# Prologue reorder: first weight blocks split later, two of the low halves moved from GpSimd to VectorE

A Trainium2 kernel in raw Bass, reviewed for correctness before it was run.

## The reference

~~~python
import math
import jax, jax.numpy as jnp
from jax import lax
import numpy as np
D_MODEL = 1024
BATCH = 1
SEQ = 2048
DEPTH = 1
DEC_BATCH = 8
DEC_SEQ = 1
PAST_LEN = 2048
PAGE_SIZE = 128
HEAD_DIM_A = 64
N_HEADS_A = D_MODEL // 128
N_KV_A = N_HEADS_A // 4
GROUP_A = N_HEADS_A // N_KV_A
WIDTH_A = N_HEADS_A * HEAD_DIM_A
WINDOW = 128
BLOCK_Q = 128
ROT_DIM = HEAD_DIM_A // 4
ROPE_THETA = 500000.0
HEAD_DIM_B = 128
N_HEADS_B = D_MODEL // 256
WIDTH_B = N_HEADS_B * HEAD_DIM_B
CHUNK_B = 64
EPS = 1e-6
PROJ_SIZES = [WIDTH_A, N_KV_A * HEAD_DIM_A, N_KV_A * HEAD_DIM_A, WIDTH_A,
              WIDTH_B, WIDTH_B, WIDTH_B, WIDTH_B]
D_IN = sum(PROJ_SIZES)
SPLIT_POINTS = [int(s) for s in np.cumsum(PROJ_SIZES)[:-1]]
kernel_name = 'hybrid_swa_sink_hgrn2_gated_merge_adaln_step'
def rms_norm(x, g):
    xf = x.astype(jnp.float32)
    y = xf * lax.rsqrt(jnp.mean(xf * xf, axis=-1, keepdims=True) + EPS)
    return (y * g.astype(jnp.float32)).astype(x.dtype)
def rope_partial(x, pos0):
    T = x.shape[1]
    pos = (pos0 + jnp.arange(T)).astype(jnp.float32)
    inv = jnp.power(ROPE_THETA, -jnp.arange(0, ROT_DIM, 2, dtype=jnp.float32) / ROT_DIM)
    ang = pos[:, None] * inv[None, :]
    cos = jnp.cos(ang)[None, :, None, :]
    sin = jnp.sin(ang)[None, :, None, :]
    xr = x[..., :ROT_DIM].astype(jnp.float32)
    x1, x2 = xr[..., :ROT_DIM // 2], xr[..., ROT_DIM // 2:]
    rot = jnp.concatenate([x1 * cos - x2 * sin, x2 * cos + x1 * sin], axis=-1).astype(x.dtype)
    return jnp.concatenate([rot, x[..., ROT_DIM:]], axis=-1)
def window_attention(q, k_all, v_all, pos0, sinks):
    B, T, H, d = q.shape
    blk = math.gcd(T, BLOCK_Q)
    nb = T // blk
    span = WINDOW + blk
    idx = (jnp.arange(nb) * blk)[:, None] + jnp.arange(span)[None, :]
    kb = k_all[:, idx]
    vb = v_all[:, idx]
    qb = q.reshape(B, nb, blk, N_KV_A, GROUP_A, d)
    s = jnp.einsum('bnikgd,bnjkd->bnkgij', qb, kb).astype(jnp.float32) * (d ** -0.5)
    tq = pos0 + jnp.arange(T).reshape(nb, blk)
    tk = pos0 - WINDOW + idx
    rel = tq[:, :, None] - tk[:, None, :]
    valid = (rel >= 0) & (rel < WINDOW) & (tk[:, None, :] >= 0)
    s = jnp.where(valid[None, :, None, None], s, -jnp.inf)
    sink = sinks.astype(jnp.float32).reshape(N_KV_A, GROUP_A)[None, None, :, :, None, None]
    m = jnp.maximum(jnp.max(s, axis=-1, keepdims=True), sink)
    p = jnp.exp(s - m)
    p = p / (jnp.sum(p, axis=-1, keepdims=True) + jnp.exp(sink - m))
    o = jnp.einsum('bnkgij,bnjkd->bnikgd', p.astype(v_all.dtype), vb)
    return o.reshape(B, T, H * d)
def hgrn2_chunked(q, log_f, k, v, s0):
    B, T, H, DK = q.shape
    C = math.gcd(T, CHUNK_B)
    n = T // C
    to_chunks = lambda a: a.reshape(B, n, C, H, a.shape[-1]).swapaxes(0, 1)
    xs = (to_chunks(q), to_chunks(log_f), to_chunks(k), to_chunks(v))
    causal = jnp.tril(jnp.ones((C, C), dtype=bool))
    def step(S, inp):
        qc, gc, kc, vc = inp
        L = jnp.cumsum(gc, axis=1)
        o_inter = jnp.einsum('bchk,bhkv->bchv', qc * jnp.exp(L), S)
        diff = L[:, :, None] - L[:, None, :]
        decay = jnp.exp(jnp.where(causal[None, :, :, None, None], diff, -jnp.inf))
        A = jnp.einsum('bihk,bjhk,bijhk->bhij', qc, kc, decay)
        o_intra = jnp.einsum('bhij,bjhv->bihv', A, vc)
        Lc = L[:, -1]
        S_new = jnp.exp(Lc)[..., None] * S + jnp.einsum(
            'bjhk,bjhv->bhkv', kc * jnp.exp(Lc[:, None] - L), vc)
        return S_new, o_inter + o_intra
    s_fin, o = lax.scan(step, s0, xs)
    o = o.swapaxes(0, 1).reshape(B, T, H, v.shape[-1])
    return o, s_fin
def mixer_layer(x, c, k_buf, v_buf, s0, pos0, lb, w_ada, b_ada, norm_g, w_in,
                q_norm_g, k_norm_g, sinks, o_norm_g, w_merge, b_merge,
                w_proj_a, w_proj_b, w_out):
    B, T, _ = x.shape
    mod = c @ w_ada + b_ada
    shift, scale, gate = jnp.split(mod[:, None, :], 3, axis=-1)
    h = rms_norm(x, norm_g) * (1 + scale) + shift
    proj = h @ w_in
    qa, ka, va, za, qb, fb, ib, zb = jnp.split(proj, SPLIT_POINTS, axis=-1)
    qa = rope_partial(rms_norm(qa.reshape(B, T, N_HEADS_A, HEAD_DIM_A), q_norm_g), pos0)
    ka = rope_partial(rms_norm(ka.reshape(B, T, N_KV_A, HEAD_DIM_A), k_norm_g), pos0)
    va = va.reshape(B, T, N_KV_A, HEAD_DIM_A)
    k_all = jnp.concatenate([k_buf.astype(ka.dtype), ka], axis=1)
    v_all = jnp.concatenate([v_buf.astype(va.dtype), va], axis=1)
    ya = window_attention(qa, k_all, v_all, pos0, sinks) * jax.nn.silu(za)
    zf = fb.reshape(B, T, N_HEADS_B, HEAD_DIM_B).astype(jnp.float32)
    lbh = lb.reshape(N_HEADS_B, HEAD_DIM_B)
    log_f = jnp.log(lbh + (1 - lbh) * jax.nn.sigmoid(zf))
    k_in = (1 - lbh) * jax.nn.sigmoid(-zf)
    o, s_new = hgrn2_chunked(qb.reshape(B, T, N_HEADS_B, HEAD_DIM_B).astype(jnp.float32), log_f, k_in,
                             ib.reshape(B, T, N_HEADS_B, HEAD_DIM_B).astype(jnp.float32),
                             s0.astype(jnp.float32))
    yb = rms_norm(o, o_norm_g).astype(x.dtype).reshape(B, T, WIDTH_B) * jax.nn.silu(zb)
    g_a, g_b = jnp.split(jax.nn.sigmoid(h @ w_merge + b_merge), 2, axis=-1)
    y = g_a * (ya @ w_proj_a) + g_b * (yb @ w_proj_b)
    out = x + gate * (y @ w_out)
    return out, k_all[:, -WINDOW:], v_all[:, -WINDOW:], s_new.astype(x.dtype)
def setup_inputs(seed: int = 0) -> dict:
    key = jax.random.key(seed)
    ks = jax.random.split(key, 24)
    f32 = jnp.float32
    nrm = lambda k, shape, s: jax.random.normal(k, shape, f32) * s
    D = D_MODEL
    return {
        'x_prompt': nrm(ks[0], (BATCH, SEQ, D), 1.0),
        'x_sample': nrm(ks[1], (DEC_BATCH, DEC_SEQ, D), 1.0),
        'cache_win_k': nrm(ks[2], (DEPTH, DEC_BATCH, WINDOW, N_KV_A, HEAD_DIM_A), 1.0),
        'cache_win_v': nrm(ks[3], (DEPTH, DEC_BATCH, WINDOW, N_KV_A, HEAD_DIM_A), 1.0),
        'state_hgrn': nrm(ks[4], (DEPTH, DEC_BATCH, N_HEADS_B, HEAD_DIM_B, HEAD_DIM_B), 0.3),
        'c_prompt': nrm(ks[5], (BATCH, D), 1.0),
        'c_sample': nrm(ks[6], (DEC_BATCH, D), 1.0),
        'w_ada': nrm(ks[7], (DEPTH, D, 3 * D), 0.5 * D ** -0.5),
        'b_ada': nrm(ks[8], (DEPTH, 3 * D), 0.02),
        'norm_g': 1.0 + nrm(ks[9], (DEPTH, D), 0.05),
        'w_in': nrm(ks[10], (DEPTH, D, D_IN), D ** -0.5),
        'q_norm_g': 1.0 + nrm(ks[11], (DEPTH, HEAD_DIM_A), 0.05),
        'k_norm_g': 1.0 + nrm(ks[12], (DEPTH, HEAD_DIM_A), 0.05),
        'sinks': nrm(ks[13], (DEPTH, N_HEADS_A), 0.5),
        'lb_logits': nrm(ks[14], (DEPTH + 1, WIDTH_B), 0.5),
        'o_norm_g': 1.0 + nrm(ks[15], (DEPTH, HEAD_DIM_B), 0.05),
        'w_merge': nrm(ks[16], (DEPTH, D, 2 * D), D ** -0.5),
        'b_merge': nrm(ks[17], (DEPTH, 2 * D), 0.1),
        'w_proj_a': nrm(ks[18], (DEPTH, WIDTH_A, D), WIDTH_A ** -0.5),
        'w_proj_b': nrm(ks[19], (DEPTH, WIDTH_B, D), WIDTH_B ** -0.5),
        'w_out': nrm(ks[20], (DEPTH, D, D), D ** -0.5),
    }
def reference(x_prompt, x_sample, cache_win_k, cache_win_v, state_hgrn, c_prompt, c_sample,
              w_ada, b_ada, norm_g, w_in, q_norm_g, k_norm_g, sinks, lb_logits, o_norm_g,
              w_merge, b_merge, w_proj_a, w_proj_b, w_out):
    lb_all = jnp.cumsum(jax.nn.softmax(lb_logits.astype(jnp.float32), axis=0), axis=0)
    xp, xs = x_prompt, x_sample
    bp = x_prompt.shape[0]
    kp_l, vp_l, sp_l, ks_l, vs_l, ss_l = [], [], [], [], [], []
    for l in range(DEPTH):
        params = (w_ada[l], b_ada[l], norm_g[l], w_in[l], q_norm_g[l], k_norm_g[l], sinks[l],
                  o_norm_g[l], w_merge[l], b_merge[l], w_proj_a[l], w_proj_b[l], w_out[l])
        zero_buf = jnp.zeros((bp, WINDOW, N_KV_A, HEAD_DIM_A), xp.dtype)
        zero_state = jnp.zeros((bp, N_HEADS_B, HEAD_DIM_B, HEAD_DIM_B), jnp.float32)
        xp, kp, vp, sp = mixer_layer(xp, c_prompt, zero_buf, zero_buf, zero_state, 0, lb_all[l], *params)
        xs, kq, vq, sq = mixer_layer(xs, c_sample, cache_win_k[l], cache_win_v[l], state_hgrn[l],
                                     PAST_LEN, lb_all[l], *params)
        kp_l.append(kp); vp_l.append(vp); sp_l.append(sp)
        ks_l.append(kq); vs_l.append(vq); ss_l.append(sq)
    return (xp, xs, jnp.stack(kp_l), jnp.stack(vp_l), jnp.stack(sp_l),
            jnp.stack(ks_l), jnp.stack(vs_l), jnp.stack(ss_l))
_drawn_inputs = setup_inputs
def setup_inputs(seed=0):
    import zlib
    import numpy as np
    out = dict(_drawn_inputs(seed))
    spreads = {}
    factors = {'q_norm_g': 27.185, 'sinks': 200.0, 'o_norm_g': 5.297, 'b_merge': 6.126}
    for name, (base, spread) in spreads.items():
        noise = np.random.default_rng([zlib.crc32(name.encode()), seed]).standard_normal(out[name].shape)
        drawn = base * np.exp(spread * noise) if base else spread * noise
        out[name] = __import__('jax').numpy.asarray(drawn.astype(out[name].dtype))
    for name, factor in factors.items():
        out[name] = (out[name] * factor).astype(out[name].dtype)
    return out
~~~

## The kernel before

This version passed the check below.

Parts that the change does not touch are left out, as marked.

~~~python
import numpy as np
import concourse.bass as bass
from concourse import mybir
from contextlib import ExitStack
F32, F32R, I32, U8 = mybir.dt.float32, mybir.dt.float32r, mybir.dt.int32, mybir.dt.uint8
ALU, ACT, AX = mybir.AluOpType, mybir.ActivationFunctionType, mybir.AxisListType
D, SEQ, NS = 1024, 2048, 8
TB, NIT = 512, 4
P, KT, NT = 128, D // 128, TB // 128
HB = 4
DH, G, M4 = 64, 2, 4
EPS = 1e-6
NEG = -1e30
C_QA, C_KA, C_VA, C_ZA, C_QB, C_FB, C_IB, C_ZB = 0, 512, 640, 768, 1280, 1792, 2304, 2816
V_ADA, V_NG, V_BM, V_LB0, V_LB1, V_OG, NV = 0, 24, 32, 48, 52, 56, 57
def _merges():
    out = [(c, j) for j in range(4) for c in ("ga", "gb")]
    for j in range(8):
        out += [("pa", j), ("pb", j)] + ([("ga", j + 2), ("gb", j + 2)] if 1 < j < 6 else [])
    return out
UNITS = ([("B", t) for t in range(NT)] + [("A", t) for t in range(NT)] + [("za", m) for m in range(4)]
         + [("f", h) for h in range(4)] + [("qb", h) for h in range(4)] + [("ib", t) for t in range(NT)] + [("zb", h) for h in range(4)]
         + _merges()
         + [(o, t) for o in ("o0", "o1") for t in range(NT)])
NU = len(UNITS)
UIX = {u: n for n, u in enumerate(UNITS)}
OUT_COLS = {"o0": (0, 4), "o1": (4, 4)}
BLOCKS = ([("q", 3), ("k", 0), ("v", 0)] + [("q", m) for m in range(3)] + [("za", m) for m in range(4)]
# ... lines 29 to 31 left out
NB = len(BLOCKS)
BIX = {u: n for n, u in enumerate(BLOCKS)}
NSLOT, NRAW = 6, 3
SLOT = [n % NSLOT for n in range(22)] + [4, 5, 2, 3]
SLOT[18:22] = [0, 1, 2, 3]
SLOT += [n % NSLOT for n in range(24)] + list(range(8))
def unit_blocks(u):
    kind, j = UNITS[u]
# ... lines 40 to 49 left out
FIRST_UNIT, FINAL_UNIT = {}, {}
# ... lines 51 to 54 left out
GROUPS = {0: [["q3", "k0", "v0"], ["q0", "q1", "q2"], ["za0", "za1", "za2", "za3"], ["f0", "f1", "f2", "f3"],
# ... lines 56 to 60 left out
GROUPS = {it: [[BIX[(n[:-1], int(n[-1]))] for n in g] for g in gs] for it, gs in GROUPS.items()}
EARLY = {BIX[n]: v for n, v in {("q", 3): .5, ("k", 0): .5, ("v", 0): 1, ("q", 0): 2, ("q", 1): 2.5,
                                ("q", 2): 3}.items()}
OUT_AT = (56.5, 57.5, 58, 59.5, 60.5, 61, 61.5, 62.5)
S_AT, PV_AT = (18, 20, 22, 25, 27, 30, 32, 35), (24, 29, 34, 38)
TILED = S_AT + PV_AT + tuple(range(42, 56, 2))
SPOT, HOLDER, ATTACH, BURST_AT, PAIR = [], [], {}, {}, {}
COST = {"A": 3, "B": 3, "pa": 2, "pb": 2}
BEGIN = [0]
# ... lines 70 to 77 left out
for _n in range(NIT * NB):
    _it, _b = divmod(_n, NB)
    kind, j = BLOCKS[_b]
    if SLOT[_b] >= NSLOT:
        _holder[SLOT[_b]] = _it * NU + UIX[("pa", 7)]
    _spot = max([SPOT[-1] if SPOT else -1, _n - NRAW if _n < 8 else -1, _holder.get(SLOT[_b], -1),
                 int(IDEAL[_n]) if _n >= 8 else -1])
    if _n - NRAW in BURST_AT and _n >= 8:
        _spot = max(_spot, int(BURST_AT[_n - NRAW] + .5))
    assert _spot < _it * NU + FIRST_UNIT[_b], (_n, _spot)
    SPOT.append(_spot)
    HOLDER.append(_holder.get(SLOT[_b], -1))
    ATTACH.setdefault(_spot, []).append(_n)
    _holder[SLOT[_b]] = _it * NU + FINAL_UNIT[_b]
    if (_n, _b) in [(_n, b) for g in GROUPS.get(_it, []) for b in g]:
        _prev = max(_prev + .5, _spot + 1, NU + 29.5 if _it else 0)
# ... lines 94 to 104 left out
SIDE, USES, BANK, PARTS = {}, {b: [] for b in ("XA", "XB", "XC", "XD")}, {}, {}
# ... lines 106 to 110 left out
SAMPLE_SLOT = {}
BAND = 160
# ... lines 113 to 190 left out
    for u in range(NU):
        for hf in (0, 1):
            for _task, _a, _bank, _key in SIDE.get((it, u, hf), []):
                if _bank:
                    if _key not in BANK:
                        BANK[_key] = _bank
                        USES[_bank].append(_key)
                    PARTS.setdefault(_key, []).append((_task, _a))
USE = {key: n for b in USES for n, key in enumerate(USES[b])}
AFTER_SCORES = {UIX[("f", 0)]: (UIX[("f", 0)], 1), UIX[("f", 1)]: (UIX[("f", 1)], 1), UIX[("f", 3)]: (UIX[("f", 3)] + 1, 0)}
SUMMED = {a: n + 1 for n, a in enumerate((2, 3, 6, 7, 8, 9, 10))}
TH = {(c, j): j for c in ("za", "f", "zb") for j in range(4)}
TH.update({(c, j): (4, 6, 0, 2, 0, 2, 0, 2)[j] + (c == "gb") for j in range(8) for c in ("ga", "gb")})
TH_PREV, _last = {}, {}
for _it in range(NIT):
    for _u in UNITS:
        if _u in TH:
            if TH[_u] in _last:
                TH_PREV[(_it,) + _u] = _last[TH[_u]]
            _last[TH[_u]] = (_it,) + _u
SEMS = (["D0_full", "D1_full", "D0_free", "D1_free"] + [f"X{c}_{w}" for c in "ABCD" for w in ("full", "free")]
        + [f"w_in{n}" for n in range(NRAW)] + ["w_hi", "w_lo", "burst", "th_full", "kk", "sq", "ssq", "qa", "k_sc",
           "lvl", "dgp", "at0", "smax", "p_exp", "p_norm", "kst", "on", "yf", "yh", "yl", "y7f", "y7h", "y7l", "x_in0", "x_in1", "xst", "rstd",
           "xn", "xm", "xh0", "xh1", "h_hi", "h_lo", "grow", "s_rows", "s_th", "s_sq8", "s_sc", "s_exp", "s_p", "ckv", "s_oT",
           "s_f", "s_ib", "esel", "s_sq", "s_yb", "s_y", "s_o", "s_o1", "s_win", "s_st_out", "xsr"]
        + ["vr"] + [f"xr{t}" for t in range(NT)] + [f"out{t}" for t in range(NT)] + [f"s_st{b}" for b in range(NS)]
        + [f"ada{k}" for k in range(2 * KT)] + [f"gw{p}" for p in range(4)]
        + ["p_late", "p_load0", "p_load1", "p_load2", "p_load3", "p_load4", "p_c", "p_T", "p_xs", "p_mod", "hm", "p_vec", "p_lb", "p_exp0", "p_rows", "p_scale", "p_x2",
           "p_x3", "p_bg", "fin", "act_step", "dve_step", "pool_step"])
def h_pairs(it, n):
    return 8 + 4 * it + n + 1
class Eng:
    def __init__(self, eng, own, sems):
        self.e, self.own, self.sems = eng, own, sems
        self.n, self.seen, self.at = {}, {}, None
    def wait_ge(self, name, n):
        if n > self.seen.get(name, 0):
            self.e.wait_ge(self.sems[name], n)
            self.seen[name] = n
    def done(self, ins, name=None, at=None, by=1):
        name = name or self.own
        self.n[name] = self.n.get(name, 0) + by
        ins.then_inc(self.sems[name], by)
        self.at = (name, at or self.n[name])
    def settle(self):
        self.wait_ge(*self.at)
    def unit_full(self, it, u):
        self.wait_ge(f"D{u % 2}_full", (it * NU + u) // 2 + 1)
    def unit_left(self, it, kind, j):
        u = UIX[(kind, j)]
        self.wait_ge(f"D{u % 2}_free", (it * NU + u) // 2 + 1)
    def leave(self, ins, it, u):
        self.done(ins, f"D{u % 2}_free", (it * NU + u) // 2 + 1)
    def full(self, *key):
        self.wait_ge(f"{BANK[key]}_full", USE[key] + 1)
    def freed(self, *key):
        self.wait_ge(f"{BANK[key]}_free", USE[key] + 1)
    def free(self, ins, *key):
        self.done(ins, f"{BANK[key]}_free", USE[key] + 1)
def build(nc, A, O):
    ctx = ExitStack()
    with ctx:
        def sb(name, shape, dt=F32):
            return ctx.enter_context(nc.sbuf_tensor(name, shape, dt))
        ident, ones = sb("ident", [P, P]), sb("ones", [P, P])
        amask = sb("amask", [P, 2, BAND])
        lmask, eye32 = sb("lmask", [P, 5, 16], U8), sb("eye32", [P, 32])
        rope = sb("rope", [P, SEQ // P + 1, 24])
        misc = sb("misc", [P, 11])
        sel, gm = misc[:, 0:9], misc[:, 9:11]
        gain4 = sb("gain4", [P, 4, DH])
        vec = sb("vec", [P, NV])
        sink_b, sink_s = sb("sink_b", [P, 8]), sb("sink_s", [8, 1])
        shift, gscale = sb("shift", [P, KT, 9]), sb("gscale", [P, KT, 9])
        gate_bc, gate_s = sb("gate_bc", [P, D]), sb("gate_s", [P, KT, NS])
        bm_half = sb("bm_half", [P, 16])
        lbt = sb("lbt", [P, 6, HB])
        fs, fb, ks, kb = (sb(n, [P, HB]) for n in ("f_scale", "f_bias", "k_scale", "k_bias"))
        og_half = sb("og_half", [P, 1])
        idle = sb("idle", [P, 1])
        state = sb("state", [P, HB, P])
        kT = sb("kT", [P, P + TB])
        vtok = sb("vtok", [P, NT + 1, P])
        kbuf = sb("kbuf", [P, NT, 2 * DH])
        h_hi, h_lo = sb("h_hi_t", [P, KT, TB], F32R), sb("h_lo_t", [P, KT, TB], F32R)
        w_raw = sb("w_raw", [P, NRAW, KT, P])
        s_st, wide_w = [], []
        for n in ("hi", "lo"):
            first = ExitStack()
            first.enter_context(nc.sbuf_tensor(f"six_{n}", [P, NSLOT * KT * P], F32))
            half = first.enter_context(nc.sbuf_tensor(f"s_st_{n}", [P, NS // 2, HB * P], F32))
            s_st += [half[:, b] for b in range(NS // 2)]
            wide_w.append(half)
            first.close()
            wide_w.append(sb(f"w_{n}_t", [P, NSLOT + 2, KT, P], F32R))
        st_a, w_hi, st_b, w_lo = wide_w
        ya_hi, ya_lo = (w[:, NSLOT:].rearrange("p s k c -> p (s k c)").rearrange("p (m n) -> p m n", m=4) for w in (w_hi, w_lo))
        R1 = sb("x_or_AT", [P, 2048])
        x_t = R1[:, :].rearrange("p (s n) -> p s n", s=2)
        xh = [R1[:, :].rearrange("p (k n) -> p k n", k=4)]
        AT = R1[:, :].rearrange("p (h n) -> p h n", h=HB)
        grow = R1[:, 0:D]
        R23 = sb("p_or_hf", [P, 2048])
        R2, R3 = R23[:, 0:1024], R23[:, 1024:2048]
        p_t = R23[:, 0:M4 * BAND].rearrange("p (n k) -> p n k", n=4)
        PT = R23[:, M4 * BAND:3 * M4 * BAND].rearrange("p (g m k) -> p g m k", g=G, m=M4)
        hf = [r[:, :].rearrange("p (k n) -> p k n", k=KT) for r in (R2, R3)]
        xh.append(R23[:, :].rearrange("p (k n) -> p k n", k=4))
# ... lines 299 to 307 left out
        rowsS = first.enter_context(nc.sbuf_tensor("rowsS", [8, 1280], F32))
# ... lines 309 to 320 left out
        sza = first.enter_context(nc.sbuf_tensor("silu_za", [P, 4, TB], F32))
        ibtok = first.enter_context(nc.sbuf_tensor("ibtok", [P, NT, HB * P], F32))
# ... lines 323 to 325 left out
        xr = first.enter_context(nc.sbuf_tensor("xr", [P, NT, D], F32))
# ... lines 327 to 329 left out
        qq = first.enter_context(nc.sbuf_tensor("qq", [P, HB, TB], F32))
        ff = first.enter_context(nc.sbuf_tensor("ff", [P, HB, TB], F32))
        kk = first.enter_context(nc.sbuf_tensor("kk", [P, HB, TB], F32))
        qT = first.enter_context(nc.sbuf_tensor("qT_or_szb", [P, M4, TB], F32))
# ... lines 334 to 369 left out
        for b, w in (("D0", 512), ("D1", 512), ("XA", 1024), ("XB", 1024), ("XC", 512), ("XD", 512)):
            pb[b] = ctx.enter_context(nc.psum_tensor(f"ps_{b}", [P, w], F32))
        XA, XB, XC, XD = (pb[b] for b in ("XA", "XB", "XC", "XD"))
        S = {n: ctx.enter_context(nc.semaphore("s_" + n)) for n in SEMS}
# ... lines 374 to 385 left out
        def block_dmas(n):
            return [(w_raw[:, n % NRAW], A["w_blocks"][n % NB].rearrange("p (k c) -> p k c", k=KT))]
        came, _c = [], [0] * NRAW
        for n in range(NIT * NB):
# ... lines 390 to 404 left out
        def _(sp):
# ... lines 406 to 411 left out
            load(R2[8:9, :], A["c_prompt"], "p_load0")
            def ada_load(k, h):
                load(ada[k].rearrange("p (s h n) -> p s h n", s=2, h=2)[:, :, h],
                     A["w_ada"][0, P * k:P * k + P, 0:2 * D].rearrange("p (s h n) -> p s h n", s=2, h=2)[:, :, h], f"ada{KT * h + k}")
            for t in range(NT):
                load(x_p[t], x[P * t:P * t + P, :], ("x_in0", "x_in1", "p_x2", "p_x3")[t])
            load(xs_row, xs, "p_load1")
            for r0, r1, n in ((V_ADA, V_NG, "b_ada"), (V_NG, V_BM, "norm_g"), (V_BM, V_LB0, "b_merge"),
# ... lines 420 to 422 left out
            for k in range(KT):
                ada_load(k, 0)
            def weights(n):
                if n >= NRAW:
                    s.wait_ge("w_lo", n - NRAW + 1)
                    if n - NRAW in bursts:
                        s.wait_ge(*bursts[n - NRAW])
# ... lines 430 to 456 left out
            def event(what, it, a):
# ... lines 458 to 493 left out
                elif what == "win":
                    for n, src in ((5, A["cache_win_k"]), (6, A["cache_win_v"])):
                        load(O[n][0, :, 0:P - 1], src[0, :, 1:P], "fin")
                elif what == "ckv":
                    s.full(0, "PV", 3)
                    s.wait_ge("s_rows", 1)
                    s.unit_left(0, "pb", 1)
                    if a == 0:
                        for n, src in ((5, qkS[:, 512:640]), (6, vS)):
                            load(O[n][0, :, P - 1].rearrange("b g d -> b (g d)"), src, "s_win")
                    else:
                        s.full(0, "sO", 0)
                    for n, c in ((0, "cache_win_k"), (1, "cache_win_v")):
                        load(ckv[:, n], A[c][0, 4 * a:4 * a + 4].rearrange("b p g d -> p b (g d)"), "ckv")
                    s.wait_ge("s_win", 32)
                    s.wait_ge("ckv", 64 * a + 32)
                    for n in range(2):
                        load(ckv[0:1, n], O[5 + n][0, 4 * a:4 * a + 4, P - 1:P].rearrange("b p g d -> p b (g d)"), "ckv")
                elif what == "sst":
                    s.unit_full(0, NU - 1)
                    for b in range(NS):
                        load(s_st[b].rearrange("p (h v) -> p h v", h=HB),
                             A["state_hgrn"][0, b].rearrange("h k v -> k h v"), f"s_st{b}")
                elif what == "sso":
                    s.freed(1, "vB", a)
                    load(O[7][0, a].rearrange("h k v -> k h v"), s_st[a].rearrange("p (h v) -> p h v", h=HB),
                         "s_st_out")
                elif what == "xsr":
                    s.wait_ge("s_yb", 1)
                    s.wait_ge("s_win", 32)
                    load(rowsS[:, 0:D], xs, "xsr")
                elif what == "ys":
                    s.freed(1, "sOT", 1)
                    load(O[1][:, 0, :], rowsS[:, 0:D], "fin")
            for n in range(NRAW):
                weights(n)
            for k in range(KT):
                ada_load(k, 1)
            load(ones[:, :], A["c_ones"], "p_load2")
            load(eye32[:, :], A["c_eye32"], "p_load2")
            load(lm_in, A["c_lmask"], "p_load2")
            load(rope[:, :, :], A["c_rope"].rearrange("p (t n) -> p t n", n=24), "p_load3")
            for n in range(4):
                load(gain4[:, n, :], A["q_norm_g" if n < 2 else "k_norm_g"].broadcast_to([P, DH]), "p_load3")
            for p in range(4):
                s.wait_ge("p_mod", (5, 6, 7, 7)[p])
                load(gate_w[p], A["w_ada"][0, 2 * P * p:2 * P * p + 2 * P, 2 * D:3 * D].rearrange(
                    "(k p) n -> p k n", p=P), f"gw{p}")
            load(amask[:, :, :], A["c_amask"].rearrange("p (a n) -> p a n", a=2), "p_load4")
            load(sink_b[:, :], A["sinks"].broadcast_to([P, 8]), "p_load4")
            load(sink_s[:, :], A["sinks"].rearrange("a h -> h a"), "p_load4", allow_slow_non_contiguous=True)
            s.full(-1, "xT", 1)
            load(bg, A["b_ada"][:, 2 * D:3 * D].broadcast_to([P, D]), "p_bg")
            for n in range(NRAW, NIT * NB):
                while events and events[0][0] <= max(SPOT[n - NRAW], BURST_AT.get(n - NRAW, 0)):
                    event(*events.pop(0)[1])
                weights(n)
            for _, e in events:
                event(*e)
            s.wait_ge("k_sc", NIT)
            s.freed(NIT - 1, "st", 3)
            for n, src in ((2, kbuf[:, 3, :]), (3, vtok[:, NT, :])):
                load(O[n][0, 0].rearrange("p g d -> p (g d)"), src, "fin")
            load(O[4][0, 0].rearrange("h k v -> k h v"), state[:, :, :], "fin")
            for t in range(NT):
                s.wait_ge(f"out{t}", 16 * NIT + 16)
            s.wait_ge("s_win", 32)
            s.wait_ge("s_st_out", 16 * NS)
            s.wait_ge("fin", 16 * 6)
        @blk.tensor
        def _(pe):
# ... lines 565 to 607 left out
            def dense(it, u, hf_):
                kind, j = UNITS[u]
                blocks = unit_blocks(u)
                bank = pb[f"D{u % 2}"]
                s0, nb = SLOT[blocks[0]], len(blocks)
                if hf_ == 0:
                    s.wait_ge(f"D{u % 2}_free", (it * NU + u) // 2)
                    s.wait_ge("w_lo", it * NB + blocks[-1] + 1)
                    if (kind, j) == ("pa", 0):
                        s.wait_ge("yl", 16 * it + 4)
# ... lines 618 to 628 left out
                for k in range(hf_ * nk // 2, (hf_ + 1) * nk // 2):
# ... lines 630 to 633 left out
                    if u == 61:
                        s.wait_ge("yl", 16 * it + 16)
                    for r, (w, a) in enumerate(((w_hi, hi), (w_hi, lo), (w_lo, hi))):
                        go, end = (k == 0 and r == 0), (k == nk - 1 and r == 2)
                        if kind in ("A", "B", "ib", *OUT_COLS):
# ... lines 639 to 644 left out
            def side(it, task, a, key):
# ... lines 646 to 679 left out
                elif task == "bu":
# ... lines 681 to 683 left out
                    c = GROUPS[it][key[2]].index(a)
                    raw, two = w_raw[:, n % NRAW:n % NRAW + 1], 1
                    if n in PAIR:
                        s.wait_ge(f"w_in{(n - 1) % NRAW}", came[n - 1])
                        first, c, two = (n - 1) % NRAW, c - 1, 2
                        raw = w_raw[:, first:first + 2] if first < 2 else w_raw[:, 2::-2]
                    kind = BLOCKS[a][0]
                    if kind == "pa":
# ... lines 692 to 846 left out
        def _(act):
            fn = nc.scalar.activation
            s = Eng(act, "act_step", S)
            def split_hi(n):
                s.wait_ge(f"w_in{n % NRAW}", came[n])
                if HOLDER[n] >= 0:
                    s.unit_full(*divmod(HOLDER[n], NU))
                s.done(fn(w_hi[:, SLOT[n % NB]], w_raw[:, n % NRAW], ACT.Copy), "w_hi")
            def squares(src, t, junk):
                for c in range(2):
                    s.wait_ge("xst", s.n.get("xst", 0))
                    s.done(fn(junk, src[:, 512 * c:512 * c + 512], ACT.Square,
                              accum_out=xst[:, 2 * t + c:2 * t + c + 1]), "xst")
            def scale_x(it, t, src):
                s.wait_ge("rstd", it + 2)
                s.done(fn(src, src, ACT.Copy, scale=rst[:, t:t + 1]), "xn")
            def h_high(it, n):
                if n == 0:
                    s.unit_full(it, UIX[("gb", 7)])
                s.wait_ge("xm", 4 * it + n + 1)
                s.done(fn(h_hi[:, 2 * n:2 * n + 2], xh[n // 2][:, 2 * n % 4:2 * n % 4 + 2], ACT.Copy), "h_hi")
            def h_high_half(t, q):
                s.freed(-1, "xT", t) if q else s.wait_ge("hm", t + 1)
                k = slice(4 * q, 4 * q + 4)
                s.done(fn(h_hi[:, k, P * t:P * t + P], hf[t % 2][:, k], ACT.Copy), "h_hi")
            s.wait_ge("x_in0", 16)
            squares(x_p[0], 0, srow[:, :])
            s.wait_ge("x_in1", 16)
            squares(x_p[1], 1, srow[:, :])
            s.wait_ge("p_x2", 16)
            squares(x_p[2], 2, srow[:, :])
            s.wait_ge("p_x3", 16)
            squares(x_p[3], 3, srow[:, :])
            for t in range(NT):
                scale_x(-1, t, x_p[t])
            s.wait_ge("p_lb", 1)
            s.done(fn(lbt[:, 1:3, :], lbt[:, 1:3, :], ACT.Exp), "p_exp0")
            for n in ATTACH[-1]:
                split_hi(n)
            h_high_half(0, 0), h_high_half(1, 0)
            s.wait_ge("p_mod", 8)
            s.done(fn(mod_rows[:, 512:1024], pb["D1"][:, :], ACT.Copy), "p_rows")
            h_high_half(0, 1), h_high_half(1, 1)
            for t in (2, 3):
                h_high_half(t, 0), h_high_half(t, 1)
            def evac(it, u):
                kind, j = UNITS[u]
                bank = pb[f"D{u % 2}"]
                if kind in ("pa", "pb", *OUT_COLS):
                    return
                s.unit_full(it, u)
                if (kind, j) in TH:
                    dst = thx(kind, j)
                    if (it, kind, j) in TH_PREV:
                        it0, k0, j0 = TH_PREV[(it, kind, j)]
                        if k0 == "f":
                            s.wait_ge("kk", 4 * it0 + j0 + 1)
                        else:
                            s.unit_left(it0, {"ga": "pa", "gb": "pb"}.get(k0, k0), j0)
                    if kind == "za":
                        s.wait_ge("ssq", 8 * it + 8)
                    if (kind, j) == ("ga", 0):
                        s.freed(it, "PV", 3)
                if kind == "f":
                    s.leave(fn(dst, bank[:, :], ACT.Tanh, scale=0.5), it, u)
                elif kind in ("ga", "gb"):
                    c = 8 * (kind == "gb") + j
                    s.leave(fn(dst, bank[:, :], ACT.Tanh, scale=0.5, bias=bm_half[:, c:c + 1]), it, u)
                elif kind in ("za", "zb"):
                    s.done(fn(dst, bank[:, :], ACT.Tanh, scale=0.5), "th_full")
                elif kind == "qb":
# ... lines 918 to 936 left out
            def side(it, task, a, key):
                if key in USE:
                    bank = pb[BANK[key]]
                if task == "gm":
                    s.full(*key)
                    s.done(fn(grow, bank[:, :], ACT.Copy), "grow")
                    s.wait_ge("grow", 1)
                    s.free(fn(idle[:, :], idle[:, :], ACT.Copy), *key)
                elif task == "bu" and PARTS[key][-1] == (task, a):
                    g = key[2]
# ... lines 947 to 1009 left out
            for it in range(NIT):
                for u in range(NU):
                    for hf_ in (0, 1):
                        if hf_:
                            evac(it, u)
                            if UNITS[u] == ("pb", 7):
# ... lines 1016 to 1018 left out
                                s.done(fn(y_hi[:, 7, P:TB], yf[:, 1, P:TB], ACT.Copy), "yh", 16 * it + 16)
                            for n in ATTACH.get(it * NU + u, []):
                                split_hi(n)
                        for task, a, _, key in SIDE.get((it, u, hf_), []):
                            side(it, task, a, key)
# ... lines 1024 to 1040 left out
        def _(dve):
            v = nc.vector
            tt, ts, stt, cp = v.tensor_tensor, v.tensor_scalar, v.scalar_tensor_tensor, v.tensor_copy
            s = Eng(dve, "dve_step", S)
            def do(ins, name=None):
                s.done(ins, name)
# ... lines 1047 to 1053 left out
            def bear():
                v.memset(idle[:, :], 0.0)
            def rsqrt(out, a, t, u):
                do(ts(t.bitcast(I32), a.bitcast(I32), 1, None, ALU.logical_shift_right))
# ... lines 1058 to 1129 left out
            do(ts(xs_row, xs_row, rs8[n8], None, ALU.mult), "p_xs")
            s.wait_ge("p_T", 2)
            do(cp(vec[:, :], XD[:, 0:NV]), "p_vec")
            lb0, lb1 = vec[:, V_LB0:V_LB1], vec[:, V_LB1:V_OG]
            do(tt(lbt[:, 0, :], lb0, lb1, ALU.max))
            s.done(tt(lbt[:, 1, :], lb0, lbt[:, 0, :], ALU.subtract))
            do(tt(lbt[:, 2, :], lb1, lbt[:, 0, :], ALU.subtract), "p_lb")
            s.done(v.memset(state[:, :, :], 0.0))
            s.done(v.memset(kT[:, 0:P], 0.0))
            s.done(v.memset(vtok[:, 0, :], 0.0))
            s.done(ts(bm_half[:, :], vec[:, V_BM:V_LB0], 0.5, None, ALU.mult))
            s.done(ts(og_half[:, :], vec[:, V_OG:NV], 0.5, None, ALU.mult))
            s.wait_ge("p_exp0", 1)
            do(tt(lbt[:, 3, :], lbt[:, 1, :], lbt[:, 2, :], ALU.add))
            do(v.reciprocal(lbt[:, 3, :], lbt[:, 3, :]))
            s.done(tt(lbt[:, 4, :], lbt[:, 1, :], lbt[:, 3, :], ALU.mult))
            do(tt(lbt[:, 5, :], lbt[:, 2, :], lbt[:, 3, :], ALU.mult))
            s.done(ts(ks[:, :], lbt[:, 5, :], -0.5, None, ALU.mult))
            s.done(ts(kb[:, :], lbt[:, 5, :], 0.5, None, ALU.mult))
            do(ts(fs[:, :], lbt[:, 5, :], 0.5, None, ALU.mult))
            do(tt(fb[:, :], lbt[:, 4, :], fs[:, :], ALU.add))
            s.wait_ge("p_mod", 4)
            s.done(cp(mod_rows[:, 0:512], pb["D0"][:, :]), "p_rows")
            s.done(cp(mod_rows[:, 1024:1536], XC[:, :]), "p_rows")
            modulation(0)
            modulate_half(0, 0), modulate_half(1, 0)
            s.wait_ge("p_mod", 8)
            s.done(cp(mod_rows[:, 1536:2048], XD[:, :]), "p_rows")
            modulation(1)
            modulate_half(0, 1), modulate_half(1, 1)
            do(tt(hS[:, :, 0:NS], XC[:, 0:NS * KT].rearrange("p (k b) -> p k b", k=KT), gscale[:, :, 0:NS],
                  ALU.mult))
            do(tt(hS[:, :, 0:NS], hS[:, :, 0:NS], shift[:, :, 0:NS], ALU.add), "p_scale")
            for t in (2, 3):
                modulate_half(t, 0), modulate_half(t, 1)
            s.wait_ge("p_load2", 48)
            s.done(cp(lmask[:, :, :].rearrange("p l n -> p (l n)"), lm_in))
            s.done(cp(esel[64:96, :], ident[64:96, 64:72]))
            s.done(cp(esel[96:104, :], ident[96:104, 96:104]))
            s.done(ts(ib2[0:32].rearrange("p (n c) -> p n c", c=P), ident[64:96].unsqueeze(1).broadcast_to([32, 4, P]),
                      0.0, None, ALU.mult))
            s.wait_ge("p_load3", 16 * 5)
            def evac(it, u):
                kind, j = UNITS[u]
                bank = pb[f"D{u % 2}"]
                if kind == "f":
                    s.unit_left(it, kind, j)
                    s.done(ts(ff[:, j, :], thx(kind, j), fs[:, j:j + 1], fb[:, j:j + 1], ALU.mult, ALU.add))
                    do(ts(kk[:, j, :], thx(kind, j), ks[:, j:j + 1], kb[:, j:j + 1], ALU.mult, ALU.add), "kk")
                elif kind == "A":
                    n = 8 * it + 4 + j
                    s.wait_ge("sq", n + 1)
                    if j >= 2:
                        s.full(it, "qtA", j - 2)
                    q = qa[:, j % 2]
                    leave(tt(q, bank[:, 0:384].rearrange("p (n d) -> p n d", d=DH),
                             gain4[:, 0:1, :].broadcast_to([P, 6, DH]), ALU.mult), it, u)
# ... lines 1187 to 1259 left out
            def side(it, task, a, key):
                if key in USE:
                    bank = pb[BANK[key]]
                if task == "late":
                    s.done(ts(selbc, ones[:, :], sel[:, 8:9], None, ALU.mult))
                    s.wait_ge("p_bg", 16)
                    do(ts(bg, bg, 0.5, None, ALU.mult), "p_late")
                elif task == "gb":
# ... lines 1268 to 1327 left out
                elif task == "S":
# ... lines 1329 to 1349 left out
                    do(tt(esk.rearrange("p (g m) -> p g m", g=G), sink4, mx.rearrange("p (g m) -> p g m", g=G),
                          ALU.subtract), "smax")
                elif task == "norm":
                    s.wait_ge("p_exp", 8 * it + a + 1)
# ... lines 1354 to 1446 left out
                elif task == "sS":
# ... lines 1448 to 1451 left out
                    do(tt(smx, smx, sink, ALU.max))
                    free(tt(ps_s, sc, smx.unsqueeze(2).broadcast_to([8, 4, P]), ALU.subtract), *key)
                    do(tt(ses, sink, smx, ALU.subtract), "s_sc")
                elif task == "snorm":
                    s.wait_ge("s_exp", a + 1)
# ... lines 1457 to 1483 left out
                elif task == "soss":
                    s.full(*key)
                    free(stt(yS[:, 4:8, 0:NS], bank[:, 0:P].rearrange("p (h b) -> p h b", b=32)[:, :, 0:NS],
                             og_half[:, 0:1], zbS, ALU.mult, ALU.mult), *key)
                    do(v.memset(idle[:, :], 0.0), "s_yb")
                elif task == "sx" and it == 1 and a < 4:
                    column_sums(it, a, key, red[:, 0])
# ... lines 1491 to 1502 left out
            for it in range(NIT):
                for u in range(NU):
                    if (it, u) == (1, 0):
# ... lines 1506 to 1508 left out
                        s.done(cp(rowsR[64:72, 0:512], ibS))
                        do(tt(rowsR[96:104, 0:512], ibS, f32(ib_hi), ALU.subtract), "s_ib")
                        do(v.memset(R3[:, :], 0.0))
                        do(cp(qz_b.rearrange("p h b c -> p h (b c)")[:, :, 0:232:33], qS), "esel")
# ... lines 1513 to 1520 left out
                            if x_ not in early:
                                side(it, x_[0], x_[1], x_[3])
                        for n in AFTER_SCORES:
                            if AFTER_SCORES[n] == (u, hf_):
                                evac(it, n)
        @blk.gpsimd
        def _(pool):
            g_ = nc.gpsimd
            s = Eng(pool, "pool_step", S)
            def split_lo(n):
                s.wait_ge("w_hi", n + 1)
                c = SLOT[n % NB]
                for k in range(0, KT, 2):
                    ins = g_.tensor_tensor(w_lo[:, c, k:k + 2], w_raw[:, n % NRAW, k:k + 2], f32(w_hi[:, c, k:k + 2]),
                                           ALU.subtract)
                s.done(ins, "w_lo")
            def h_low(it, n):
                s.wait_ge("h_hi", h_pairs(it, n))
                for k in (2 * n, 2 * n + 1):
                    for c in (slice(0, 256), slice(256, TB)):
                        ins = g_.tensor_tensor(h_lo[:, k, c], xh[n // 2][:, k % 4, c], f32(h_hi[:, k, c]), ALU.subtract)
                s.done(ins, "h_lo")
            def low(dst, hi, n):
                s.wait_ge("yh", n + 1)
                src = yf[:, n % 2, :]
                if dst.shape[-1] != TB:
                    src = src.rearrange("p (m n) -> p m n", m=4)
                s.done(g_.tensor_tensor(dst, src, f32(hi), ALU.subtract), "yl", n + 1)
            for n in ATTACH[-1]:
                split_lo(n)
            for n, (t, q) in enumerate(((0, 0), (1, 0), (0, 1), (1, 1), (2, 0), (2, 1), (3, 0), (3, 1))):
                s.wait_ge("h_hi", n + 1)
                k, c = slice(4 * q, 4 * q + 4), slice(P * t, P * t + P)
                s.done(g_.tensor_tensor(h_lo[:, k, c], hf[t % 2][:, k], f32(h_hi[:, k, c]), ALU.subtract), "h_lo")
            for it in range(NIT):
                for u in range(NU):
                    for hf_ in (0, 1):
                        if hf_:
                            if UNITS[u] == ("pb", 7):
                                s.wait_ge("y7h", it + 1)
                                s.done(g_.tensor_tensor(y_lo[:, 7, 0:P], yf[:, 1, 0:P], f32(y_hi[:, 7, 0:P]), ALU.subtract), "y7l")
                                s.wait_ge("yh", 16 * it + 16)
                                s.done(g_.tensor_tensor(y_lo[:, 7, P:TB], yf[:, 1, P:TB], f32(y_hi[:, 7, P:TB]),
                                                        ALU.subtract), "yl", 16 * it + 16)
                            for n in ATTACH.get(it * NU + u, []):
                                split_lo(n)
                        for task, a, _, key in SIDE.get((it, u, hf_), []):
                            if task == "at0":
                                if it:
                                    s.wait_ge("h_lo", h_pairs(it - 1, 3))
                                else:
                                    s.freed(0, "gb", 0)
                                    s.freed(0, "gS", 0)
                                for c in range(0, 2048, 512):
                                    ins = g_.memset(R1[:, c:c + 512], 0.0)
                                s.done(ins, "at0")
                            elif task == "hh":
                                h_low(it, a)
                            elif task == "PV":
                                c = slice(P * a, P * a + P)
# ... lines 1581 to 1584 left out
                            elif task == "vB":
                                s.wait_ge(f"s_st{a}", 16)
                                o = s_st[a].rearrange("p (h n) -> p h n", h=HB)
                                s.done(g_.tensor_tensor(o, o, fS[:, :, a:a + 1].broadcast_to([P, HB, P]), ALU.mult), "s_f")
                        if hf_ and UNITS[u][0] == "pb" and UNITS[u][1] < 7:
                            j = UNITS[u][1]
# ... lines 1591 to 1638 left out
OUTS = [(1, SEQ, D), (NS, 1, D), (1, 1, P, G, DH), (1, 1, P, G, DH), (1, 1, HB, P, P),
        (1, NS, P, G, DH), (1, NS, P, G, DH), (1, NS, HB, P, P)]
INS = ["x_prompt", "x_sample", "cache_win_k", "cache_win_v", "state_hgrn", "c_prompt", "c_sample", "w_ada",
       "b_ada", "norm_g", "w_in", "q_norm_g", "k_norm_g", "sinks", "lb_logits", "o_norm_g", "w_merge",
       "b_merge", "w_proj_a", "w_proj_b", "w_out"]
def kernel(**inputs):
# ... lines 1645 to 1651 left out
    aps = {n: nc.dram_tensor(f"in_{n}", a.shape, mybir.dt.from_np(a.dtype), kind="ExternalInput").ap()
           for n, a in arrays.items()}
    outs = [nc.dram_tensor(f"out_{n}_dram", s, F32, kind="ExternalOutput").ap() for n, s in enumerate(OUTS)]
# ... lines 1655 to 1658 left out
~~~

## The change

The change shortens the start-up path. The second half of the `w_ada` load is queued ahead of the first three weight blocks, and ScalarE makes the first modulated `h_hi` halves before it splits weights. VectorE computes the low halves of blocks 0 and 1 and signals `w_lo0`. GpSimd turns those signals into the usual `w_lo` counts with two tiny memsets, then handles block 2 itself between its `h_lo` pieces.

~~~diff
--- before.py
+++ after.py
@@ -215,9 +215,9 @@
            "s_f", "s_ib", "esel", "s_sq", "s_yb", "s_y", "s_o", "s_o1", "s_win", "s_st_out", "xsr"]
         + ["vr"] + [f"xr{t}" for t in range(NT)] + [f"out{t}" for t in range(NT)] + [f"s_st{b}" for b in range(NS)]
         + [f"ada{k}" for k in range(2 * KT)] + [f"gw{p}" for p in range(4)]
         + ["p_late", "p_load0", "p_load1", "p_load2", "p_load3", "p_load4", "p_c", "p_T", "p_xs", "p_mod", "hm", "p_vec", "p_lb", "p_exp0", "p_rows", "p_scale", "p_x2",
-           "p_x3", "p_bg", "fin", "act_step", "dve_step", "pool_step"])
+           "p_x3", "p_bg", "fin", "w_lo0", "act_step", "dve_step", "pool_step"])
 def h_pairs(it, n):
     return 8 + 4 * it + n + 1
 class Eng:
     def __init__(self, eng, own, sems):
@@ -266,9 +266,9 @@
         bm_half = sb("bm_half", [P, 16])
         lbt = sb("lbt", [P, 6, HB])
         fs, fb, ks, kb = (sb(n, [P, HB]) for n in ("f_scale", "f_bias", "k_scale", "k_bias"))
         og_half = sb("og_half", [P, 1])
-        idle = sb("idle", [P, 1])
+        idle, idle_pool = sb("idle", [P, 1]), sb("idle_pool", [P, 1])
         state = sb("state", [P, HB, P])
         kT = sb("kT", [P, P + TB])
         vtok = sb("vtok", [P, NT + 1, P])
         kbuf = sb("kbuf", [P, NT, 2 * DH])
@@ -524,12 +524,12 @@
                     load(rowsS[:, 0:D], xs, "xsr")
                 elif what == "ys":
                     s.freed(1, "sOT", 1)
                     load(O[1][:, 0, :], rowsS[:, 0:D], "fin")
+            for k in range(KT):
+                ada_load(k, 1)
             for n in range(NRAW):
                 weights(n)
-            for k in range(KT):
-                ada_load(k, 1)
             load(ones[:, :], A["c_ones"], "p_load2")
             load(eye32[:, :], A["c_eye32"], "p_load2")
             load(lm_in, A["c_lmask"], "p_load2")
             load(rope[:, :, :], A["c_rope"].rearrange("p (t n) -> p t n", n=24), "p_load3")
@@ -880,13 +880,13 @@
             for t in range(NT):
                 scale_x(-1, t, x_p[t])
             s.wait_ge("p_lb", 1)
             s.done(fn(lbt[:, 1:3, :], lbt[:, 1:3, :], ACT.Exp), "p_exp0")
-            for n in ATTACH[-1]:
-                split_hi(n)
             h_high_half(0, 0), h_high_half(1, 0)
+            split_hi(0)
             s.wait_ge("p_mod", 8)
             s.done(fn(mod_rows[:, 512:1024], pb["D1"][:, :], ACT.Copy), "p_rows")
+            split_hi(1), split_hi(2)
             h_high_half(0, 1), h_high_half(1, 1)
             for t in (2, 3):
                 h_high_half(t, 0), h_high_half(t, 1)
             def evac(it, u):
@@ -1154,8 +1154,11 @@
             modulation(0)
             modulate_half(0, 0), modulate_half(1, 0)
             s.wait_ge("p_mod", 8)
             s.done(cp(mod_rows[:, 1536:2048], XD[:, :]), "p_rows")
+            for n in range(2):
+                s.wait_ge("w_hi", n + 1)
+                s.done(tt(w_lo[:, SLOT[n]], w_raw[:, n], f32(w_hi[:, SLOT[n]]), ALU.subtract), "w_lo0")
             modulation(1)
             modulate_half(0, 1), modulate_half(1, 1)
             do(tt(hS[:, :, 0:NS], XC[:, 0:NS * KT].rearrange("p (k b) -> p k b", k=KT), gscale[:, :, 0:NS],
                   ALU.mult))
@@ -1545,11 +1548,14 @@
                 src = yf[:, n % 2, :]
                 if dst.shape[-1] != TB:
                     src = src.rearrange("p (m n) -> p m n", m=4)
                 s.done(g_.tensor_tensor(dst, src, f32(hi), ALU.subtract), "yl", n + 1)
-            for n in ATTACH[-1]:
-                split_lo(n)
             for n, (t, q) in enumerate(((0, 0), (1, 0), (0, 1), (1, 1), (2, 0), (2, 1), (3, 0), (3, 1))):
+                if n == 2:
+                    for b in range(2):
+                        s.wait_ge("w_lo0", b + 1)
+                        s.done(g_.memset(idle_pool[:, :], 0.0), "w_lo")
+                    split_lo(2)
                 s.wait_ge("h_hi", n + 1)
                 k, c = slice(4 * q, 4 * q + 4), slice(P * t, P * t + P)
                 s.done(g_.tensor_tensor(h_lo[:, k, c], hf[t % 2][:, k], f32(h_hi[:, k, c]), ALU.subtract), "h_lo")
             for it in range(NIT):
~~~

## The check

The check is the build for the chip, then a run in the instruction-level simulator with its race detector on. The run must end, and the outputs must be finite and agree with the reference within bounds. The ways it can end:

A. it passes
B. a data race: two accesses to the same memory (SBUF, PSUM or DRAM) that nothing orders, a PSUM bank conflict among them
C. a semaphore race: a wait that different increments can meet, or an increment or clear that is not ordered with a wait and can change what the wait sees
D. deadlock or hang: instructions wait on each other for ever, whether the build finds the cycle, the simulator stops, or the run times out
E. NaN or inf turns up in an output or on the way
F. wrong values: finite, but they differ from the reference by more than the check allows
G. a read of memory that was never written or still holds another tile's data, or an access out of bounds
H. the build refuses the kernel: no space, an operand or instruction that the hardware rules do not allow, or a check of the builder such as low-precision accumulation
I. the chip stops the program with an error

## The review, before the run

**Low halves of blocks 0 and 1.** VectorE writes `w_lo[:, SLOT[n]]` for n = 0, 1, and `SLOT` starts 0, 1, 2.
- It reads `w_raw` and `w_hi` after `s.wait_ge("w_hi", n + 1)`. ScalarE had already waited for `w_in{n}`, so the DMA is ordered transitively.
- Readers still wait on `w_lo`. The chain is VectorE `w_lo0`, then GpSimd `s.wait_ge("w_lo0", b + 1)`, then the memset that increments `w_lo`, then PE or SP.
- SP refills `w_raw[0]` for block 3 only after `w_lo >= 1`, which now follows VectorE's read.

**Counts.** `ATTACH[-1]` is [0, 1, 2]: for n < 3, `n - NRAW` never exceeds -1, no holder exists, and block 3 has spot 0.
- `w_hi` receives 1, 2, 3 in order from ScalarE.
- `w_lo` receives two memset increments and one from `split_lo(2)`, all from GpSimd, so it reaches 3 as before.
- `w_lo0` has one incrementer and one waiter, with values 1 and 2.
- Relaying through GpSimd avoids two engines incrementing `w_lo`.

**Deadlock.**
- VectorE reaches the `w_hi` waits after both early `modulate_half` calls and its `p_mod` 8 wait.
- ScalarE needs `hm` 1 and 2 (already given), then `w_in0`, then `p_mod` 8, then `w_in1` and `w_in2`.
- SP issues the `ada` loads and `weights(0..2)` with no wait, since n < NRAW, and reaches its `p_mod` waits only later.
- PE needs nothing from these splits to reach `p_mod` 8. VectorE already waited for that value at the same place.
- GpSimd does `h_lo` pieces 0 and 1, then waits for `w_lo0` 2 and `w_hi` 3. Neither depends on `h_lo` 3. Any reuse of `hf` by `modulate_half(2, ·)` comes later in VectorE's program. No cycle.

**`p_rows`.** ScalarE's increment still follows `h_high_half(1, 0)`, hence VectorE's first two increments. A wait for the first two cannot be met by the wrong one.

**Order of `h_hi` and `h_lo`.** Both sequences keep their (t, q) order, so `h_hi >= n + 1` still names the same piece. GpSimd's first two `h_lo` pieces no longer follow `split_lo`. They read `hf` and `h_hi`, not weights.

**Aliasing.** `s_st` lies behind `six_hi` and `six_lo`, in slots 6 and 7. Slots 0 to 2 were written during the same start-up phase before, so delaying the writes adds no visible conflict.

**Operands and numerics.** The VectorE subtract has two SBUF inputs, both starting at partition 0, and shapes [P, KT, P]. It is the same fp32 subtraction into the same F32R tensor. `f32` is already used in VectorE code, and `n` is already a local there.

**Least trust: the two memsets of `idle_pool`.** They write the same bytes on one engine, and the second waits only for `w_lo0` 2, not for the first memset. `squares` waits on its own `xst` while reusing `junk`, and `at0` waits on its own `h_lo`, so a detector strict about same-engine writes could object.

Against that, nobody reads `idle_pool` and both writes store 0.0. The Trainium skill's GPSIMD Engine Reference gives each core the same partitions in every instruction and warns about reads of another core's partitions, which do not occur here. The existing `split_lo` also lets its last chunk's increment stand for the earlier chunks, so in-order GpSimd completion is already relied on. A separate tensor also avoids a cross-engine clash with `idle`.

**Space.** `idle_pool` adds 4 bytes per partition before any padding. The visible SBUF tensors are large and part of the allocation is hidden, so a full SBUF cannot be excluded. `SEMS` grows from 128 to 129 names, under the 256 hardware semaphores on the core that the Trainium skill's overview states, of which some are reserved.

A 75%, B 11%, C 2%, D 3%, E 0.5%, F 1.5%, G 1%, H 5.5%, I 0.5%

Forecast: A

## The result

The version failed with a data race.

~~~text
RaceCondition: Single-core race (core 0)
WRITE(idle_pool) without proper synchronization with prior op WRITE(idle_pool) which is Pool instruction #8, but this WRITE is only synchronized with Pool instructions through #4.
Prior Instruction I-16668 :  PL Memset wait:S[s_w_lo0]>=1 out=[dt.float32@idle_pool_set:[[1, 128], [1, 1]]] mode=Const constant=0  update:S[s_w_lo]++1
Current Instruction I-16670 :  PL Memset wait:S[s_w_lo0]>=2 out=[dt.float32@idle_pool_set:[[1, 128], [1, 1]]] mode=Const constant=0  update:S[s_w_lo]++1
~~~

## The repair

A later version passed the same check. Against the failing version:

~~~diff
--- before.py
+++ after.py
@@ -261,19 +261,19 @@
         gain4 = sb("gain4", [P, 4, DH])
         vec = sb("vec", [P, NV])
         sink_b, sink_s = sb("sink_b", [P, 8]), sb("sink_s", [8, 1])
         shift, gscale = sb("shift", [P, KT, 9]), sb("gscale", [P, KT, 9])
         gate_bc, gate_s = sb("gate_bc", [P, D]), sb("gate_s", [P, KT, NS])
         bm_half = sb("bm_half", [P, 16])
         lbt = sb("lbt", [P, 6, HB])
         fs, fb, ks, kb = (sb(n, [P, HB]) for n in ("f_scale", "f_bias", "k_scale", "k_bias"))
         og_half = sb("og_half", [P, 1])
-        idle, idle_pool = sb("idle", [P, 1]), sb("idle_pool", [P, 1])
+        idle, idle_pool = sb("idle", [P, 1]), sb("idle_pool", [P, 2])
         state = sb("state", [P, HB, P])
         kT = sb("kT", [P, P + TB])
         vtok = sb("vtok", [P, NT + 1, P])
         kbuf = sb("kbuf", [P, NT, 2 * DH])
         h_hi, h_lo = sb("h_hi_t", [P, KT, TB], F32R), sb("h_lo_t", [P, KT, TB], F32R)
         w_raw = sb("w_raw", [P, NRAW, KT, P])
         s_st, wide_w = [], []
         for n in ("hi", "lo"):
             first = ExitStack()
@@ -1547,19 +1547,19 @@
                 s.wait_ge("yh", n + 1)
                 src = yf[:, n % 2, :]
                 if dst.shape[-1] != TB:
                     src = src.rearrange("p (m n) -> p m n", m=4)
                 s.done(g_.tensor_tensor(dst, src, f32(hi), ALU.subtract), "yl", n + 1)
             for n, (t, q) in enumerate(((0, 0), (1, 0), (0, 1), (1, 1), (2, 0), (2, 1), (3, 0), (3, 1))):
                 if n == 2:
                     for b in range(2):
                         s.wait_ge("w_lo0", b + 1)
-                        s.done(g_.memset(idle_pool[:, :], 0.0), "w_lo")
+                        s.done(g_.memset(idle_pool[:, b:b + 1], 0.0), "w_lo")
                     split_lo(2)
                 s.wait_ge("h_hi", n + 1)
                 k, c = slice(4 * q, 4 * q + 4), slice(P * t, P * t + P)
                 s.done(g_.tensor_tensor(h_lo[:, k, c], hf[t % 2][:, k], f32(h_hi[:, k, c]), ALU.subtract), "h_lo")
             for it in range(NIT):
                 for u in range(NU):
                     for hf_ in (0, 1):
                         if hf_:
                             if UNITS[u] == ("pb", 7):
~~~

## Which parts matter

Each of these was run through the same check:

- only the part of the repair at lines 270 to 270 (from `idle, idle_pool = sb("idle", [P, 1]), sb("idle_pool", [P, 1])`) of the failing version: failed with a data race, as before
- only the part of the repair at lines 1556 to 1556 (from `s.done(g_.memset(idle_pool[:, :], 0.0), "w_lo")`) of the failing version: was refused by the build ("IndexError: slice (Some(1), Some(2), None) for dimension 1 is out of range [0, 1] for [128, 1] /   line 1661, in kernel: build(nc, aps, outs) /   line 1529, in build: @blk.gpsimd")

## Why

The fault is in the relay that the change adds on GpSimd:

`for b in range(2):`
`s.wait_ge("w_lo0", b + 1)`
`s.done(g_.memset(idle_pool[:, :], 0.0), "w_lo")`

Both trips write the whole of `idle_pool`, which this version declares as `sb("idle_pool", [P, 1])`. The two memsets therefore write the same 4 bytes in each of 128 partitions. The message shows both with `out=[dt.float32@idle_pool_set:[[1, 128], [1, 1]]]`. I-16668 waits for `S[s_w_lo0]>=1`, so it is trip b = 0. I-16670 waits for `S[s_w_lo0]>=2`, so it is trip b = 1.

The only wait between the two memsets is on `w_lo0`. VectorE increments that semaphore after its own subtracts, and those wait on ScalarE's `w_hi`. Neither wait says anything about the first memset on GpSimd. The first memset announces its completion on `w_lo`, and GpSimd does not wait for `w_lo` between the two trips. `Eng.done` attaches an increment and keeps its own counts; it adds no wait.

That gives the tool's arithmetic. The prior write is Pool instruction #8, and the current write is known to follow Pool instructions only through #4. The detector does not count GpSimd's queue order as ordering between these two writes, so it reports two unordered writes to one place.

The repair has two lines, and both are needed:
- `idle_pool[:, b:b + 1]` gives each trip its own column. The two writes no longer share a byte, so there is nothing left to order.
- `sb("idle_pool", [P, 2])` supplies the second column.

The runs of parts confirm this. The wider tensor alone failed with the same race, because both memsets still wrote all of it. The sliced write alone was refused with an IndexError, because column 1 does not exist in `[128, 1]`. So the slice removes the race and the width makes the slice legal.

This is a cure rather than a silencing of the check, since the overlap itself is gone. The relay stays sound. Each `w_lo` increment still follows its `w_lo0` value. Even if the memsets' increments changed places, a `w_lo` of 1 would imply that block 0 is done, and a `w_lo` of 2 that blocks 0 and 1 are done.

Waiting for `w_lo` to reach 1 before the second memset should also order the two writes (not run).

The rest of the change is not at fault: the moved `ada_load` and `split_hi` calls, VectorE's two subtracts and the `w_lo0` semaphore. The repair leaves them as they are, and the repaired version passes.

The evidence does not settle which instruction is Pool #4, nor how GpSimd came to be known synchronized through it. It also does not show why VectorE's dummy memsets of `idle` passed before, since the waits around many of them are in omitted lines.

## On a chip

Probably only the checker objects: both writes store 0.0 and the printed code never reads `idle_pool`, so the bytes are the same in either order. The Trainium skill's GPSIMD Engine Reference says consecutive Pool instructions are not a barrier between cores, but the hazard it measures is a read of partitions that another core wrote, and no such read occurs here. This rests on that page and the printed code; no chip run is shown.

## The review in hindsight

The review found the exact pair of writes and the missing wait: "They write the same bytes on one engine, and the second waits only for `w_lo0` 2, not for the first memset". It then forecast A and gave B 11%.

The step that went wrong begins "Against that, nobody reads `idle_pool` and both writes store 0.0." That argues that the race is harmless on silicon. The check asks whether anything orders the two accesses, and the values written do not enter into it.

Another support was that `split_lo` "lets its last chunk's increment stand for the earlier chunks". This does not carry over. The chunks of one call write disjoint slices, `w_lo[:, c, k:k + 2]`, so they do not test two writes to one address. One signal standing for several disjoint writes is a different matter from ordering an overlap.

The printed code held the better precedent, and the review cited it before setting it aside. `squares` waits for its own last `xst` before reusing `junk`, and the `at0` task on GpSimd, in every iteration after the first, waits for its own `h_lo` before clearing `R1`. Same-engine waits on reuse in a passing kernel are a hint of what the detector may demand.

The checks of counts, deadlock and the `w_hi` to `w_lo0` to `w_lo` chain are borne out by the repaired version, which keeps them unchanged and passes.

## What to carry to other kernels

When a dummy instruction exists only to carry a semaphore increment, treat its output as a real write. If it runs more than once, give each run its own bytes or wait for the previous one.

This detector does not accept queue order on GpSimd as ordering between two writes to the same bytes, even when the value is the same and nothing reads it. A wait on another engine's semaphore does not by itself order an earlier instruction of the waiting engine: check that the semaphore's chain includes that instruction's completion.
